# A change to a kernel

A Trainium2 kernel in Tile. Each change is traced through the code before it is run; then its result is given, and at the end why.

## The inputs

From the reference program:

~~~python
D_MODEL = 1024
BATCH = 1
SEQ = 1024
DEPTH = 1
N_HEADS = 8
N_KV_HEADS = 2
HEAD_DIM = 64
ATTN_WIDTH = N_HEADS * HEAD_DIM
CONV_CH = D_MODEL - ATTN_WIDTH
N_IDX_HEADS = 8
IDX_DIM = 64
TOPK_MAX = 256
CONV_K = 31
D_FF = 4 * D_MODEL
ROPE_THETA = 500000.0
Q_BLOCK = 128
EPS = 1e-6
SPLITS = (ATTN_WIDTH, N_KV_HEADS * HEAD_DIM, N_KV_HEADS * HEAD_DIM,
          N_IDX_HEADS * IDX_DIM, IDX_DIM, N_IDX_HEADS, 2 * CONV_CH)
D_IN = ATTN_WIDTH + 4 * N_KV_HEADS * HEAD_DIM // 2 + N_IDX_HEADS * IDX_DIM + IDX_DIM + N_IDX_HEADS + 2 * CONV_CH
kernel_name = "hybrid_dsa_conformer_adaln_layer"
_drawn_inputs = setup_inputs
def setup_inputs(seed: int = 0) -> dict:
    key = jax.random.key(seed)
    ks = jax.random.split(key, 20)
    f32 = jnp.float32
    nrm = lambda k, shp, s: jax.random.normal(k, shp, f32) * s
    x = jax.random.normal(ks[0], (BATCH, SEQ, D_MODEL), f32)
    c = jax.random.normal(ks[1], (BATCH, D_MODEL), f32)
    offset = jax.random.randint(ks[2], (BATCH, 1), 0, 1024, dtype=jnp.int32)
    positions = offset + jnp.arange(SEQ, dtype=jnp.int32)[None, :]
    return {
        "x": x,
        "c": c,
        "positions": positions,
        "w_ada": nrm(ks[3], (DEPTH, D_MODEL, 6 * D_MODEL), 0.5 * D_MODEL ** -0.5),
        "b_ada": nrm(ks[4], (DEPTH, 6 * D_MODEL), 0.01),
        "g_mix": 1.0 + nrm(ks[5], (DEPTH, D_MODEL), 0.02),
        "w_in": nrm(ks[6], (DEPTH, D_MODEL, D_IN), D_MODEL ** -0.5),
        "conv_w": nrm(ks[7], (DEPTH, CONV_K, CONV_CH), CONV_K ** -0.5),
        "conv_b": nrm(ks[8], (DEPTH, CONV_CH), 0.01),
        "conv_norm_g": 1.0 + nrm(ks[9], (DEPTH, CONV_CH), 0.02),
        "conv_norm_b": nrm(ks[10], (DEPTH, CONV_CH), 0.01),
        "w_out": nrm(ks[11], (DEPTH, D_MODEL, D_MODEL), D_MODEL ** -0.5),
        "g_mlp": 1.0 + nrm(ks[12], (DEPTH, D_MODEL), 0.02),
        "w_up": nrm(ks[13], (DEPTH, D_MODEL, D_FF), D_MODEL ** -0.5),
        "w_down": nrm(ks[14], (DEPTH, D_FF, D_MODEL), D_FF ** -0.5),
        "g_final": 1.0 + nrm(ks[15], (D_MODEL,), 0.02),
    }
def setup_inputs(seed=0):
    import zlib
    import numpy as np
    out = dict(_drawn_inputs(seed))
    spreads = {}
    factors = {'b_ada': 3.574,
     'g_mix': 8.0,
     'conv_b': 53.506,
     'conv_norm_g': 108.381,
     'conv_norm_b': 200.0,
     'g_mlp': 17.474,
     'g_final': 21.138}
    for name, (base, spread) in spreads.items():
        noise = np.random.default_rng([zlib.crc32(name.encode()), seed]).standard_normal(out[name].shape)
        drawn = base * np.exp(spread * noise) if base else spread * noise
        out[name] = __import__('jax').numpy.asarray(drawn.astype(out[name].dtype))
    for name, factor in factors.items():
        out[name] = (out[name] * factor).astype(out[name].dtype)
    return out
~~~

## The kernel

This version passes the check below. Parts that the changes do not touch are left out, as marked.

~~~python
from contextlib import ExitStack
from fractions import Fraction
import concourse.bass as bass
import concourse.tile as tile
from concourse import mybir
from concourse._compat import with_exitstack
from concourse.masks import make_identity
FT = mybir.dt.float32
FR = mybir.dt.float32r
BF = mybir.dt.bfloat16
I32 = mybir.dt.int32
U8 = mybir.dt.uint8
AF = mybir.ActivationFunctionType
OP = mybir.AluOpType
S = 1024
D = 1024
KD = D // 128
NB = S // 128
NH = 8
# ... lines 20 to 25 left out
NEG = -3.0e38
EXCL = -1.0e30
# ... lines 28 to 33 left out
C2 = _part(TWO_PI - C1, 21)
C3 = _part(TWO_PI - C1 - C2, 33)
C4 = TWO_PI - C1 - C2 - C3
INV_FREQ = [500000.0 ** (-j / 8.0) for j in range(8)]
@with_exitstack
def layer(ctx, tc, x, c, positions, w_ada, b_ada, g_mix, w_in, conv_w, conv_b,
          conv_norm_g, conv_norm_b, w_out, g_mlp, w_up, w_down, g_final, out, dump=None):
    nc = tc.nc
    V, A, P, T, SP = nc.vector, nc.scalar, nc.gpsimd, nc.tensor, nc.sync
    x, positions = x[0], positions[0]
    w_ada, w_in, conv_w, w_out, w_up, w_down = (a[0] for a in (w_ada, w_in, conv_w, w_out, w_up, w_down))
    out = out[0]
    def dbg(name, ap):
        if dump and name in dump:
            SP.dma_start(dump[name], ap)
    const = ctx.enter_context(tc.tile_pool(name="const", bufs=1))
    wpool = ctx.enter_context(tc.tile_pool(name="wpool", bufs=1))
# ... lines 51 to 58 stand in the diff
        return big.tile([128, 8, 512], FR, name="half", bufs=4)
    def bcast_row(src, off, n):
        return bass.AP(tensor=src.tensor, offset=src.offset + off, ap=[[0, 128], [1, n]])
    def mm3(ps, ah, al, bh, bl, first, last):
        T.matmul(ps, ah, bh, start=first, stop=False)
        T.matmul(ps, ah, bl, start=False, stop=False)
        T.matmul(ps, al, bh, start=False, stop=last)
# ... lines 66 to 73 stand in the diff
        v = raw[:, :nch * cols].rearrange("p (k n) -> p k n", k=nch)
        o = 0
        for s, n in srcs:
            SP.dma_start(v[:, :, o:o + n], s)
            o += n
# ... lines 79 to 88 stand in the diff
    cwT = const.tile([128, 4, CK], FT, name="cwT")
# ... lines 90 to 96 stand in the diff
                    fill=EXCL, base=0, channel_multiplier=1)
    half_c = const.tile([128, 8], FT, name="half_c")
    P.memset(half_c, -0.5)
    cond = const.tile([128, 8], FT, name="cond")
    condb, bada, gmix, gmlp = vT[:, 0:8], vT[:, 8:56], vT[:, 56:64], vT[:, 64:72]
    convb, cng, cnb = vT[:, 72:76], vT[:, 76:80], vT[:, 80:84]
    def rsqrt(dst, ms, tmp, n):
        P.tensor_tensor(dst, ms, half_c[:, :n], op=OP.pow)
        V.tensor_tensor(tmp, ms, dst, op=OP.mult)
# ... lines 106 to 128 stand in the diff
        A.activation(cond, condb, AF.Silu)
        posf = st.tile([8, 128], FT, name="posf")
        V.tensor_copy(posf, posi)
        tq = tp_tile()
        T.transpose(tq[:, 0, :8], posf, ident[:8, :8])
        posT = st.tile([128, 8], FT, name="posT")
        V.tensor_copy(posT, tq[:, 0, :8])
        ang = st.tile([128, NB, 8], FT, name="ang")
        for j in range(8):
            V.tensor_scalar(ang[:, :, j], posT, INV_FREQ[j], None, op0=OP.mult)
        m, mh, ml, rr = (st.tile([128, NB, 8], FT, name=n) for n in ("m", "mh", "ml", "rr"))
        def rint(dst, src, k):
            V.tensor_scalar(dst, src, k, MAGIC, op0=OP.mult, op1=OP.add)
            V.tensor_scalar(dst, dst, MAGIC, None, op0=OP.subtract)
        def take(n, k):
            V.scalar_tensor_tensor(rr, n, -float(k), rr, op0=OP.mult, op1=OP.add)
        rint(m, ang, float(1 / (TWO_PI * 2048)))
        rint(mh, m, 1.0 / 512)
        V.tensor_scalar(mh, mh, 512.0, None, op0=OP.mult)
# ... lines 148 to 154 left out
        take(m, C1)
        take(m, C2)
        take(mh, 2048 * C3)
        take(ml, 2048 * C3)
        take(m, C3 + C4)
        take(mh, 2048 * C4)
        take(ml, 2048 * C4)
        V.tensor_scalar(rr, rr, 3.1415925, -3.1415925, op0=OP.min, op1=OP.max)
        A.activation(sn[:, :, 0:8], rr, AF.Sin)
        A.activation(ml, rr, AF.Abs)
        V.tensor_scalar(ml, ml, -1.0, 1.5707963267948966, op0=OP.mult, op1=OP.add)
        A.activation(cs[:, :, 0:8], ml, AF.Sin)
        V.tensor_copy(sn[:, :, 8:16], sn[:, :, 0:8])
        V.tensor_copy(cs[:, :, 8:16], cs[:, :, 0:8])
        tw = tp_tile()
        for j in range(4):
            T.transpose(tw[:, j, :CK], cwr[:, j * 128:(j + 1) * 128], ident[:CK, :CK])
# ... lines 172 to 178 stand in the diff
            col = slice(g0, g0 + 4)
            V.tensor_scalar(ms[:, col], ms[:, col], 1.0 / D, EPS, op0=OP.mult, op1=OP.add)
            rsqrt(rs[:, col], ms[:, col], tmp1[:, col], 4)
        for b in range(NB):
            V.tensor_scalar(xs[b], xs[b], rs[:, b:b + 1], None, op0=OP.mult)
            for q in range(2):
                t = tp_tile()
                for j in range(4):
                    k = 4 * q + j
                    T.transpose(t[:, j, :], xs[b][:, k * 128:(k + 1) * 128], ident)
# ... lines 189 to 199 stand in the diff
        V.scalar_tensor_tensor(a1, a1, 1.0, gmix, op0=OP.add, op1=OP.mult)
        for hf in range(2):
            hT[hf] = (half_tile(), half_tile())
        for k in range(KD):
            xk = xT[:, k, :]
            V.tensor_scalar(xk, xk, a1[:, k:k + 1], sh1[:, k:k + 1], op0=OP.mult, op1=OP.add)
            for hf in range(2):
                hi, lo = hT[hf]
                A.activation(hi[:, k, :], xk[:, hf * 512:(hf + 1) * 512], AF.Copy)
                (V if (k + hf) % 2 == 0 else P).tensor_tensor(
                    lo[:, k, :], xk[:, hf * 512:(hf + 1) * 512], hi[:, k, :].bitcast(FT), op=OP.subtract)
        for k in range(KD):
            dbg("hT", xT[:, k, :]) if k == 0 else None
    def hblk(b, k, s):
        return hT[b // 4][s][:, k, (b % 4) * 128:(b % 4 + 1) * 128]
    att = ctx.enter_context(ExitStack())
    at = att.enter_context(tc.tile_pool(name="att", bufs=1, reuse_waits="tile"))
    def win(c0, n, k0, nk):
        return w_in[k0 * 128:(k0 + nk) * 128, c0:c0 + n].rearrange("(k p) n -> p k n", p=128)
    kk = [at.tile([128, 4, 192], FT, name="kk", tag="glu", bufs=2) for _ in range(2)]
    vv = at.tile([128, NB, 128], FT, name="vv")
    wi = at.tile([128, NB, 8], FT, name="wi", bufs=1)
    pieces = []
# ... lines 223 to 237 stand in the diff
        cb = cs[:, b0:b0 + nb, :] if nb > 1 else cs[:, b0, None, :].to_broadcast([128, heads, 16])
        sb = sn[:, b0:b0 + nb, :] if nb > 1 else sn[:, b0, None, :].to_broadcast([128, heads, 16])
        V.tensor_tensor(ta, n16, cb, op=OP.mult)
        V.tensor_tensor(tb_, n16, sb, op=OP.mult)
        V.tensor_tensor(n16[:, :, 0:8], ta[:, :, 0:8], tb_[:, :, 8:16], op=OP.subtract)
        V.tensor_tensor(n16[:, :, 8:16], ta[:, :, 8:16], tb_[:, :, 0:8], op=OP.add)
    def rtmp(n):
        return (at.tile([128, 8, 16], FT, name="ra", bufs=1)[:, :n, :],
                at.tile([128, 8, 16], FT, name="rb", bufs=1)[:, :n, :])
    def stack_keys(col, tag):
        hi, lo = (at.tile([128, S], FR, name="keys", tag=tag, bufs=4) for _ in range(2))
        for g0 in (0, 4):
            kt = kk[g0 // 4]
            rope(kt[:, :, col:col + 16], g0, 4, 1, *rtmp(4))
            src = kt[:, :, None, col:col + 64].to_broadcast([128, 4, 2, 64])
            nh = at.tile([128, 4, 2, 64], FR, name="nh", tag="pt", bufs=4)
            nl = at.tile([128, 4, 2, 64], FR, name="nl", tag="pt", bufs=4)
            V.tensor_copy(nh, src)
            V.tensor_tensor(nl, src, nh.bitcast(FT), op=OP.subtract)
            for n, dst in ((nh, hi), (nl, lo)):
                t = tp_tile(FR)
                for i in range(4):
                    T.transpose(t[:, i, :], n[:, i, :, :], identr)
                A.copy(dst[:, g0 * 128:(g0 + 4) * 128], t.bitcast(FT).rearrange("p a b -> p (a b)"))
        return hi, lo
    kih, kil = stack_keys(128, "y")
    ks = [stack_keys(64 * g, "ks") for g in range(2)]
    def split_heads(src, nh):
        qs = at.tile([128, 8, 2, 64], FR, name="qs", bufs=1)
        v = src.rearrange("p (h d) -> p h d", d=64)
        A.activation(qs[:, :nh, 0, :], v, AF.Copy)
        V.tensor_tensor(qs[:, :nh, 1, :], v, qs[:, :nh, 0, :].bitcast(FT), op=OP.subtract)
        qT = []
        for h0 in range(0, nh, 4):
            t = tp_tile(FR)
            for i in range(4):
                T.transpose(t[:, i, :], qs[:, h0 + i, :, :], identr)
            qq = at.tile([128, 4, 128], FR, name="qT", bufs=3)
            (A.copy if h0 == 0 else V.tensor_copy)(qq, t.bitcast(FT))
            qT += [qq[:, i, :] for i in range(4)]
        return qT
    def spans(n):
        return [(0, n)] if n <= 512 else [(0, n // 2), (n // 2, n // 2)]
# ... lines 281 to 317 stand in the diff
        for k0 in (0, 4):
            h, l = load_w([(win(1352 + 128 * j, 128, k0, 4), 128), (win(1864 + 128 * j, 128, k0, 4), 128)], 4, 256)
            w += [(h[:, i, :], l[:, i, :]) for i in range(4)]
        gl = at.tile([128, CK - 1 + S], FT, name="glu", bufs=2)
        glus[j] = gl
        P.memset(gl[:, 0:CK - 1], 0.0)
        for hf in range(2):
            ph, pl = hT[hf]
            pa, pg = mm_tile(), mm_tile()
            for o, p in ((128, pg), (0, pa)):
# ... lines 328 to 334 stand in the diff
        y = at.tile([128, S], FT, name="y", tag="y", bufs=4)
        ych[j] = y
        gl = glus[j]
        V.tensor_scalar(y, gl[:, 0:S], cwT[:, j, 0:1], convb[:, j:j + 1], op0=OP.mult, op1=OP.add)
        for tap in range(1, CK):
            V.scalar_tensor_tensor(y, gl[:, tap:tap + S], cwT[:, j, tap:tap + 1], y, op0=OP.mult, op1=OP.add)
        dbg(f"y{j}", y)
# ... lines 342 to 358 stand in the diff
            T.matmul(ps, ones, acc[:, s * 512:(s + 1) * 512], start=True, stop=True)
            V.tensor_tensor(dst[:, s * 512:(s + 1) * 512], ps, dst[:, s * 512:(s + 1) * 512], op=OP.add)
    def ada_col(part, dst):
        acc = ada_part(part)
        ps = mm_tile(8)
        for k in range(KD):
            T.matmul(ps[:, k:k + 1], acc[:, k * 128:(k + 1) * 128], ones[:, 0:1], start=True, stop=True)
        V.tensor_tensor(dst, ps, bada[:, part * 8:part * 8 + 8], op=OP.add)
    bias = {0: caus[:, 128:256], 1: caus}
    bits = const.tile([128, 8], I32, name="bits")
    flag = const.tile([128, 8], I32, name="flag")
# ... lines 370 to 382 stand in the diff
        V.tensor_scalar(bits[:, cols], flag[:, cols], -(1 << 30), None, op0=OP.bitwise_xor)
        for bit in range(30, -1, -1):
            for b in bs:
                L = (b + 1) * 128
                col = slice(b, b + 1)
                sj = at.tile([128, S], U8, name="sj", bufs=1)[:, :L]
                A.activation(sj, score[b], AF.Sign, bias=bits[:, col].bitcast(FT), accum_out=cnt[:, col])
                V.tensor_scalar(flag[:, col], cnt[:, col], float(2 * TOPK - 1 - L), float(1 << bit),
# ... lines 391 to 396 stand in the diff
            thr = thrs[:, col]
            V.tensor_scalar(thr, bits[:, col].bitcast(FT), -1.0, None, op0=OP.mult)
            count(b, thr, OP.is_gt, cnt)
            V.tensor_scalar(cnt[:, col], cnt[:, col], float(TOPK), 5.9604652e-08, op0=OP.is_ge, op1=OP.mult)
            V.tensor_scalar(thr2[:, col], thr, -1.0, None, op0=OP.mult)
            V.tensor_tensor(thr2[:, col], thr2[:, col], thr, op=OP.max)
            V.scalar_tensor_tensor(thr, thr2[:, col], cnt[:, col], thr, op0=OP.mult, op1=OP.add)
            count(b, thr, OP.is_gt, cnt)
            V.tensor_scalar(cnt[:, col], cnt[:, col], -1.0, float(TOPK), op0=OP.mult, op1=OP.add)
            e = at.tile([128, S], BF, name="e", tag="pt", bufs=4)[:, :L]
            r = at.tile([128, S], FT, name="r", tag="qs", bufs=1)[:, :L]
            V.tensor_scalar(e, score[b], thr, None, op0=OP.is_equal)
            V.tensor_tensor_scan(r, e, e, 0.0, op0=OP.add, op1=OP.bypass)
            V.scalar_tensor_tensor(e, r, cnt[:, col], e, op0=OP.is_gt, op1=OP.mult)
            V.scalar_tensor_tensor(e, score[b], thr, e, op0=OP.is_lt, op1=OP.add)
# ... lines 412 to 425 stand in the diff
            kh, kl = ks[h // 4]
            sb = at.tile([128, S], FT, name="sb", bufs=3)[:, :L]
# ... lines 428 to 434 stand in the diff
                                       op1=OP.max, accum_out=mx[:, i:i + 1])
            if len(sp) == 2:
                V.tensor_tensor(mx[:, 0:1], mx[:, 0:1], mx[:, 1:2], op=OP.max)
            V.tensor_scalar(mx[:, 2:3], mx[:, 0:1], -0.125, None, op0=OP.mult)
            A.activation(sb, sb, AF.Exp, bias=mx[:, 2:3], scale=0.125, accum_out=rsum[:, h:h + 1])
            for i0 in range(0, b + 1, 4):
                ni = min(4, b + 1 - i0)
                t = tp_tile()
                for i in range(ni):
                    T.transpose(t[:, i, :], sb[:, (i0 + i) * 128:(i0 + i + 1) * 128], ident)
                pt = at.tile([128, 4, 128], FT, name="pt", tag="pt", bufs=4)
                A.copy(pt[:, :ni, :], t[:, :ni, :])
                for i in range(ni):
                    T.matmul(po[:, h * 64:(h + 1) * 64], pt[:, i, :],
                             vv[:, i0 + i, 64 * (h // 4):64 * (h // 4) + 64],
                             start=(i0 + i == 0), stop=(i0 + i == b))
        rinv = at.tile([128, 8], FT, name="rinv", bufs=2)
        V.reciprocal(rinv, rsum)
        o = at.tile([128, 512], FT, name="o", tag="qn", bufs=2)
        V.tensor_tensor(o.rearrange("p (h d) -> p h d", d=64), po.rearrange("p (h d) -> p h d", d=64),
                        rinv[:, :, None].to_broadcast([128, 8, 64]), op=OP.mult)
        dbg(f"o{b}", o)
        t = tp_tile()
        for i in range(4):
            T.transpose(t[:, i, :], o[:, i * 128:(i + 1) * 128], ident)
        put(mix[b // 4], slice(0, 4), b, t)
    def put(pair, ks_, b, t):
        hi, lo = pair
        cols = slice((b % 4) * 128, (b % 4 + 1) * 128)
        A.copy(hi[:, ks_, cols], t)
        V.tensor_tensor(lo[:, ks_, cols], t, hi[:, ks_, cols].bitcast(FT), op=OP.subtract)
    def conv_norm(b):
        t = tp_tile()
        for j in range(4):
            T.transpose(t[:, j, :], ych[j][:, b * 128:(b + 1) * 128], ident)
        st6 = at.tile([128, 6], FT, name="st6", bufs=2)
        mv = at.tile([128, 4], FT, name="mv", bufs=2)
        V.bn_stats(st6, t.rearrange("p a b -> p (a b)"))
        V.bn_aggr(mv[:, 0:2], st6)
        V.tensor_scalar(mv[:, 1:2], mv[:, 1:2], EPS, None, op0=OP.add)
        rsqrt(mv[:, 2:3], mv[:, 1:2], mv[:, 3:4], 1)
        yn = at.tile([128, 4, 128], FT, name="yn", tag="qn", bufs=2)
        V.tensor_scalar(yn, t, mv[:, 0:1], mv[:, 2:3], op0=OP.subtract, op1=OP.mult)
        t = tp_tile()
        ys = at.tile([128, 4, 128], FT, name="ys", tag="pt", bufs=4)
        for j in range(4):
# ... lines 481 to 524 stand in the diff
        mh_, ml_ = mix[hf]
        x2 = {}
        for b in range(4):
            x2[b] = at.tile([128, D], FT, name="x2", tag="y", bufs=4)
            SP.dma_start(x2[b], x[(4 * hf + b) * 128:(4 * hf + b + 1) * 128, :])
        for n0 in range(4):
            w = []
            for k0 in (0, 4):
                h, l = load_w([(w_out[k0 * 128:(k0 + 4) * 128, n0 * 256:(n0 + 1) * 256]
                                .rearrange("(k p) n -> p k n", p=128), 256)], 4, 256)
                w += [(h[:, i, :], l[:, i, :]) for i in range(4)]
            cols = slice(n0 * 256, (n0 + 1) * 256)
            for b in range(4):
                ps = mm_tile(256)
                for k in range(KD):
                    mm3(ps, mh_[:, k, b * 128:(b + 1) * 128], ml_[:, k, b * 128:(b + 1) * 128], *w[k],
                        k == 0, k == KD - 1)
                tm = at.tile([128, 256], FT, name="tm2", tag="pt", bufs=4)
                V.tensor_tensor(tm, ps, gt1[:, cols], op=OP.mult)
                V.tensor_tensor(x2[b][:, cols], x2[b][:, cols], tm, op=OP.add)
        h2T[hf] = (half_tile(), half_tile())
        for b in range(4):
            bb = 4 * hf + b
            SP.dma_start(x2_d[bb * 128:(bb + 1) * 128, :], x2[b])
            dbg(f"x2{bb}", x2[b])
            jk = at.tile([128, S], U8, name="sj", bufs=1)
            q4 = at.tile([128, 4], FT, name="q4", bufs=2)
            A.activation(jk, x2[b], AF.Square, accum_out=q4[:, 0:1])
            V.tensor_scalar(q4[:, 1:2], q4[:, 0:1], 1.0 / D, EPS, op0=OP.mult, op1=OP.add)
            rsqrt(q4[:, 2:3], q4[:, 1:2], q4[:, 3:4], 1)
            V.tensor_scalar(x2[b], x2[b], q4[:, 2:3], None, op0=OP.mult)
            for q in range(2):
                t = tp_tile()
                hr = at.tile([128, 4, 128], FT, name="hr", tag="pt", bufs=4)
                for j in range(4):
                    k = 4 * q + j
                    T.transpose(t[:, j, :], x2[b][:, k * 128:(k + 1) * 128], ident)
# ... lines 562 to 578 stand in the diff
        w = []
        for k0 in (0, 4):
            h, l = load_w([(w_up[k0 * 128:(k0 + 4) * 128, f0:f0 + 256].rearrange("(k p) n -> p k n", p=128), 256)],
                          4, 256)
            w += [(h[:, i, :], l[:, i, :]) for i in range(4)]
        uh, ul, wd = {}, {}, {}
        for fc in range(2):
            uh[fc] = ml_.tile([128, S], FR, name="uh", bufs=3)
# ... lines 587 to 598 stand in the diff
                A.copy(uh[fc][:, cols], rl)
                V.tensor_tensor(ul[fc][:, cols], rl, uh[fc][:, cols].bitcast(FT), op=OP.subtract)
# ... lines 601 to 606 stand in the diff
                cols = slice(s * 512, (s + 1) * 512)
                for fc in range(2):
                    r = slice(b * 128, (b + 1) * 128)
                    mm3(ps, uh[fc][:, r], ul[fc][:, r], wd[fc][0][:, cols], wd[fc][1][:, cols], fc == 0, fc == 1)
                if fg == 0:
                    A.copy(acc[b][:, cols], ps)
                else:
                    V.tensor_tensor(acc[b][:, cols], ps, acc[b][:, cols], op=OP.add)
            if fg == NG - 1:
                xr = ml_.tile([128, D], FT, name="xr", bufs=2)
                SP.dma_start(xr, x2_d[b * 128:(b + 1) * 128, :])
                V.tensor_tensor(acc[b], acc[b], gt2, op=OP.mult)
                V.tensor_tensor(acc[b], acc[b], xr, op=OP.add)
                q4 = ml_.tile([128, 4], FT, name="q4", bufs=2)
                A.activation(xr, acc[b], AF.Square, accum_out=q4[:, 0:1])
                V.tensor_scalar(q4[:, 1:2], q4[:, 0:1], 1.0 / D, EPS, op0=OP.mult, op1=OP.add)
                rsqrt(q4[:, 2:3], q4[:, 1:2], q4[:, 3:4], 1)
                V.scalar_tensor_tensor(acc[b], acc[b], q4[:, 2:3], gfin, op0=OP.mult, op1=OP.mult)
                SP.dma_start(out[b * 128:(b + 1) * 128, :], acc[b])
_INS = ["x", "c", "positions", "w_ada", "b_ada", "g_mix", "w_in", "conv_w", "conv_b", "conv_norm_g",
        "conv_norm_b", "w_out", "g_mlp", "w_up", "w_down", "g_final"]
def kernel(**inputs):
# ... lines 629 to 637 left out
    args.append(nc.dram_tensor("out_0_dram", (1, S, D), FT, kind="ExternalOutput").ap())
# ... lines 639 to 642 left out
~~~

## The check

Each version is built for the chip and then run in the instruction-level simulator with its race detector on. The run must end, and the outputs must be finite and agree with the reference within bounds. A version can fail by a data race, a semaphore race, a deadlock, NaN or inf, wrong values, a read of memory that it has not written, or a refusal by the build. The simulator fills memory that was never written with NaN and refuses most reads of bytes that still belong to an earlier tile. Tile gives a tile its slot at its first write; tiles of one tag take their slots in the order in which the code first writes them, while other ready work may be reordered; a deadlock over slots is found when the kernel is built.

## Change 1, to the kernel above

~~~diff
--- before.py
+++ after.py
@@ -51,8 +51,10 @@
     big = ctx.enter_context(tc.tile_pool(name="big", bufs=1))
     dram = ctx.enter_context(tc.tile_pool(name="dram", bufs=1, space=bass.MemoryType.DRAM))
     psum = ctx.enter_context(tc.tile_pool(name="psum", bufs=1, space=bass.MemoryType.PSUM))
-    def mm_tile(n=512, dt=FT):
-        return psum.tile([128, n], dt, name="mm", bufs=5)
+    def mm_tile(n=512):
+        return psum.tile([128, n], FT, name="mm", bufs=3)
+    def mc_tile(n=512):
+        return psum.tile([128, n], FT, name="mc", bufs=2)
     def tp_tile(dt=FT):
         return psum.tile([128, 4, 128], dt, name="tp", bufs=2)
     def half_tile():
@@ -66,8 +68,9 @@
     def split_w(raw, n, lo_engine=None):
         hi = wpool.tile([128, 1024], FR, name="whi", bufs=4)
         lo = wpool.tile([128, 1024], FR, name="wlo", bufs=4)
-        A.activation(hi[:, :n], raw[:, :n], AF.Copy)
-        (lo_engine or P).tensor_tensor(lo[:, :n], raw[:, :n], hi[:, :n].bitcast(FT), op=OP.subtract)
+        with tc.high_priority(offset=3000):
+            A.activation(hi[:, :n], raw[:, :n], AF.Copy)
+            (lo_engine or P).tensor_tensor(lo[:, :n], raw[:, :n], hi[:, :n].bitcast(FT), op=OP.subtract)
         return hi, lo
     def load_w(srcs, nch, cols, lo_engine=None):
         raw = wpool.tile([128, 1024], FT, name="wraw", bufs=2)
@@ -79,10 +82,8 @@
         hi, lo = split_w(raw, nch * cols, lo_engine)
         return (hi[:, :nch * cols].rearrange("p (k n) -> p k n", k=nch),
                 lo[:, :nch * cols].rearrange("p (k n) -> p k n", k=nch))
-    ident = const.tile([128, 128], FT, name="ident")
-    make_identity(nc, ident)
     identr = const.tile([128, 128], FR, name="identr")
-    V.tensor_copy(identr, ident)
+    ident = identr.bitcast(FT)
     ones = const.tile([128, 128], FT, name="ones")
     P.memset(ones, 1.0)
     vT = const.tile([128, 84], FT, name="vT")
@@ -90,7 +91,6 @@
     cs = const.tile([128, NB, 16], FT, name="cs")
     sn = const.tile([128, NB, 16], FT, name="sn")
     modT = const.tile([128, 32], FT, name="modT")
-    gt1 = const.tile([128, D], FT, name="gt1", tag="row", bufs=1)
     caus = const.tile([128, 256], BF, name="caus")
     P.memset(caus, 0.0)
     P.affine_select(caus[:, 128:256], caus[:, 128:256], pattern=[[-1, 128]], compare_op=OP.is_ge,
@@ -106,23 +106,27 @@
         V.tensor_tensor(tmp, tmp, dst, op=OP.mult)
         V.tensor_scalar(tmp, tmp, -0.5, 1.5, op0=OP.mult, op1=OP.add)
         V.tensor_tensor(dst, dst, tmp, op=OP.mult)
+    q_d = dram.tile([S, 512], FT, name="q_d")
+    qi_d = dram.tile([S, 512], FT, name="qi_d")
+    x2_d = dram.tile([S, D], FT, name="x2_d")
     hT = {}
     with tc.tile_pool(name="start", bufs=1, reuse_waits="tile") as st:
+        idf = st.tile([128, 128], FT, name="idf")
+        make_identity(nc, idf)
+        V.tensor_copy(identr, idf)
         rows = st.tile([84, 128], FT, name="rows")
         cwr = st.tile([CK, CCH], FT, name="cwr")
         posi = st.tile([8, 128], I32, name="posi")
-        xs = [st.tile([128, D], FT, name="xs", bufs=4) for _ in range(NB)]
+        xs = [st.tile([128, D], FT, name="xs", bufs=8) for _ in range(NB)]
         SP.dma_start(rows[0:8], c.rearrange("o (k p) -> (o k) p", p=128))
         SP.dma_start(posi, positions.rearrange("(k p) -> k p", p=128))
-        for b in range(4):
+        for b in range(NB):
             SP.dma_start(xs[b], x[b * 128:(b + 1) * 128, :])
         r0 = 8
         for a, n in ((b_ada, 48), (g_mix, 8), (g_mlp, 8), (conv_b, 4), (conv_norm_g, 4), (conv_norm_b, 4)):
             A.dma_start(rows[r0:r0 + n], a.rearrange("o (k p) -> (o k) p", p=128))
             r0 += n
         A.dma_start(cwr, conv_w)
-        for b in range(4, NB):
-            SP.dma_start(xs[b], x[b * 128:(b + 1) * 128, :])
         tv = tp_tile()
         T.transpose(tv[:, 0, :84], rows, ident[:84, :84])
         V.tensor_copy(vT, tv[:, 0, :84])
@@ -172,7 +176,7 @@
         V.tensor_copy(cwT, tw[:, :, :CK])
         xT = st.tile([128, KD, S], FT, name="xT")
         ms, rs, tmp1 = (st.tile([128, 8], FT, name=n) for n in ("ms", "rs", "tmp1"))
-        junk = st.tile([128, D], BF, name="junk")
+        junk = st.tile([128, D], U8, name="junk")
         for b in range(NB):
             A.activation(junk, xs[b], AF.Square, accum_out=ms[:, b:b + 1])
         for g0 in (0, 4):
@@ -189,11 +193,13 @@
                 (V.tensor_copy if q else A.copy)(xT[:, 4 * q:4 * q + 4, b * 128:(b + 1) * 128], t)
         pa = mm_tile()
         for k in range(KD):
-            wa = st.tile([128, 2 * D], FT, name="wa", bufs=4)
-            A.dma_start(wa, w_ada[k * 128:(k + 1) * 128, 0:2 * D])
-            for j in range(16):
-                T.matmul(pa[:, j:j + 1], wa[:, j * 128:(j + 1) * 128], cond[:, k:k + 1],
-                         start=(k == 0 and j == 0), stop=(k == KD - 1 and j == 15), skip_group_check=True)
+            for part in range(2):
+                wa = st.tile([128, D], FT, name="wa", bufs=6)
+                SP.dma_start(wa, w_ada[k * 128:(k + 1) * 128, part * D:(part + 1) * D])
+                for i in range(8):
+                    j = 8 * part + i
+                    T.matmul(pa[:, j:j + 1], wa[:, i * 128:(i + 1) * 128], cond[:, k:k + 1],
+                             start=(k == 0 and j == 0), stop=(k == KD - 1 and j == 15), skip_group_check=True)
         V.tensor_tensor(modT[:, 0:16], pa[:, 0:16], bada[:, 0:16], op=OP.add)
         sh1 = modT[:, 0:8]
         a1 = modT[:, 8:16]
@@ -223,15 +229,16 @@
     for k0, nk in ((0, 3), (3, 3), (6, 2)):
         h, l = load_w([(win(512, 256, k0, nk), 256), (win(1280, 72, k0, nk), 72)], nk, 328, V if k0 < 6 else P)
         pieces += [(h[:, i, :], l[:, i, :]) for i in range(nk)]
-    for g0 in (0, 4):
-        ps = [mm_tile(328) for _ in range(4)]
+    for g0, gn in ((0, 3), (3, 3), (6, 2)):
+        ps = [mm_tile(328) for _ in range(gn)]
         for k in range(KD):
-            for i in range(4):
+            for i in range(gn):
                 mm3(ps[i], hblk(g0 + i, k, 0), hblk(g0 + i, k, 1), *pieces[k], k == 0, k == KD - 1)
-        for i in range(4):
-            A.copy(kk[g0 // 4][:, i, 0:128], ps[i][:, 0:128])
+        for i in range(gn):
+            kt = kk[(g0 + i) // 4][:, (g0 + i) % 4, :]
+            A.copy(kt[:, 0:128], ps[i][:, 0:128])
             V.tensor_copy(vv[:, g0 + i, :], ps[i][:, 128:256])
-            A.copy(kk[g0 // 4][:, i, 128:192], ps[i][:, 256:320])
+            A.copy(kt[:, 128:192], ps[i][:, 256:320])
             V.tensor_scalar(wi[:, g0 + i, :], ps[i][:, 320:328], float(NH ** -0.5), None, op0=OP.mult)
     def rope(v3, b0, nb, heads, ta, tb_):
         n16 = v3
@@ -281,37 +288,41 @@
     order = [7, 6, 5, 4, 3, 2]
     score = {b: at.tile([128, S], FT, name="sb", bufs=3)[:, :(b + 1) * 128] if b > 5 else
              at.tile([128, (b + 1) * 128], FT, name=f"score{b}") for b in order}
-    for g in range(2):
-        w = []
-        for k0 in (0, 4):
-            h, l = load_w([(win(768 + 256 * g, 256, k0, 4), 256)], 4, 256)
-            w += [(h[:, i, :], l[:, i, :]) for i in range(4)]
-        for b in order:
-            ps = mm_tile(256)
-            for k in range(KD):
-                mm3(ps, hblk(b, k, 0), hblk(b, k, 1), *w[k], k == 0, k == KD - 1)
-            qn = at.tile([128, 512], FT, name="qn", bufs=2)[:, :256]
-            A.copy(qn, ps)
-            rope(qn.rearrange("p (h d) -> p h d", d=64)[:, :, 0:16], b, 1, 4, *rtmp(4))
-            qT = split_heads(qn, 4)
-            for i in range(4):
-                wcol = wi[:, b, 4 * g + i:4 * g + i + 1]
-                for s0, n in spans((b + 1) * 128):
-                    ps = mm_tile(n)
-                    T.matmul(ps, qT[i], kih[:, s0:s0 + n], start=True, stop=False)
-                    T.matmul(ps, qT[i], kil[:, s0:s0 + n], start=False, stop=True)
-                    rl = at.tile([128, 512], FT, name="rl", tag="pt", bufs=4)[:, :n]
-                    A.activation(rl, ps, AF.Relu, scale=0.125)
-                    sc = score[b][:, s0:s0 + n]
-                    if g == 0 and i == 0:
-                        V.tensor_scalar(sc, rl, wcol, None, op0=OP.mult)
-                    else:
-                        V.scalar_tensor_tensor(sc, rl, wcol, sc, op0=OP.mult, op1=OP.add)
-            if g == 1:
-                d = score[b][:, b * 128:(b + 1) * 128]
-                P.affine_select(d, d, pattern=[[-1, 128]], compare_op=OP.is_ge, fill=NEG, base=0,
-                                channel_multiplier=1)
-                dbg(f"score{b}", score[b])
+    def proj_heads(c0, blocks, dst):
+        for g in range(2):
+            w = []
+            for k0 in (0, 4):
+                h, l = load_w([(win(c0 + 256 * g, 256, k0, 4), 256)], 4, 256)
+                w += [(h[:, i, :], l[:, i, :]) for i in range(4)]
+            for b in blocks:
+                ps = mm_tile(256)
+                for k in range(KD):
+                    mm3(ps, hblk(b, k, 0), hblk(b, k, 1), *w[k], k == 0, k == KD - 1)
+                qe = at.tile([128, 512], FT, name="qe", tag="fe", bufs=2)[:, :256]
+                A.copy(qe, ps)
+                rope(qe.rearrange("p (h d) -> p h d", d=64)[:, :, 0:16], b, 1, 4, *rtmp(4))
+                SP.dma_start(dst[b * 128:(b + 1) * 128, 256 * g:256 * g + 256], qe)
+    def load_heads(src, b):
+        qn = at.tile([128, 512], FT, name="qn", bufs=2)
+        SP.dma_start(qn, src[b * 128:(b + 1) * 128, :])
+        return split_heads(qn, 8)
+    def index_scores(b):
+        qT = load_heads(qi_d, b)
+        for h in range(NH):
+            for s0, n in spans((b + 1) * 128):
+                ps = mc_tile(n)
+                T.matmul(ps, qT[h], kih[:, s0:s0 + n], start=True, stop=False)
+                T.matmul(ps, qT[h], kil[:, s0:s0 + n], start=False, stop=True)
+                rl = at.tile([128, 512], FT, name="rl", tag="pt", bufs=4)[:, :n]
+                A.activation(rl, ps, AF.Relu, scale=0.125)
+                sc = score[b][:, s0:s0 + n]
+                if h == 0:
+                    V.tensor_scalar(sc, rl, wi[:, b, h:h + 1], None, op0=OP.mult)
+                else:
+                    V.scalar_tensor_tensor(sc, rl, wi[:, b, h:h + 1], sc, op0=OP.mult, op1=OP.add)
+        d = score[b][:, b * 128:(b + 1) * 128]
+        P.affine_select(d, d, pattern=[[-1, 128]], compare_op=OP.is_ge, fill=NEG, base=0, channel_multiplier=1)
+        dbg(f"score{b}", score[b])
     ych, glus = {}, {}
     def glu_chunk(j):
         w = []
@@ -328,7 +339,7 @@
                 for k in range(KD):
                     h, l = w[k]
                     mm3(p, h[:, o:o + 128], l[:, o:o + 128], ph[:, k, :], pl[:, k, :], k == 0, k == KD - 1)
-            sg = at.tile([128, 512], FT, name="sg", tag="pt", bufs=4)
+            sg = at.tile([128, 512], FT, name="sg", tag="fe", bufs=2)
             A.activation(sg, pg, AF.Sigmoid)
             V.tensor_tensor(gl[:, CK - 1 + hf * 512:CK - 1 + (hf + 1) * 512], pa, sg, op=OP.mult)
     def conv_chunk(j):
@@ -342,17 +353,14 @@
     def ada_part(part):
         acc = at.tile([128, D], FT, name="acc", tag="y", bufs=4)
         for k in range(KD):
-            wa = wpool.tile([128, D], FT, name="wraw", bufs=2)
+            wa = acc if k == 0 else at.tile([128, D], FT, name="wa", tag="y" if k % 2 else "sb",
+                                            bufs=4 if k % 2 else 3)
             SP.dma_start(wa, w_ada[k * 128:(k + 1) * 128, part * D:(part + 1) * D])
-            if k == 0:
-                P.tensor_scalar(acc, wa, cond[:, 0:1], None, op0=OP.mult)
-            else:
-                tm = at.tile([128, D], FT, name="tm", tag="y", bufs=4)
-                P.tensor_scalar(tm, wa, cond[:, k:k + 1], None, op0=OP.mult)
-                P.tensor_tensor(acc, acc, tm, op=OP.add)
+            P.tensor_scalar(wa, wa, cond[:, k:k + 1], None, op0=OP.mult)
+            if k:
+                P.tensor_tensor(acc, acc, wa, op=OP.add)
         return acc
-    def ada_row(part, dst, pool, tag):
-        acc = ada_part(part)
+    def ada_row(part, dst, acc):
         SP.dma_start(dst, bcast_row(b_ada, part * D, D))
         for s in range(2):
             ps = mm_tile()
@@ -370,13 +378,13 @@
     cnt = const.tile([128, 8], FT, name="cnt")
     thrs = const.tile([128, 8], FT, name="thrs")
     thr2 = const.tile([128, 8], FT, name="thr2")
-    def topk(bs):
+    def count(b, thr, op, dst):
+        jk = at.tile([128, S], U8, name="jk", bufs=1)[:, :(b + 1) * 128]
+        V.tensor_scalar(jk, score[b], thr, 0.0, op0=op, op1=OP.add, accum_out=dst[:, b:b + 1])
+    def search(bs):
         n = len(bs)
         c0 = bs[-1]
         cols = slice(c0, c0 + n)
-        def count(b, thr, op, dst):
-            jk = at.tile([128, S], U8, name="jk", bufs=1)[:, :(b + 1) * 128]
-            V.tensor_scalar(jk, score[b], thr, 0.0, op0=op, op1=OP.add, accum_out=dst[:, b:b + 1])
         for b in bs:
             count(b, 0.0, OP.is_ge, cnt)
         V.tensor_scalar(flag[:, cols], cnt[:, cols], float(TOPK), -1.0, op0=OP.is_lt, op1=OP.mult)
@@ -391,6 +399,7 @@
                                 op0=OP.is_lt, op1=OP.mult)
                 V.scalar_tensor_tensor(bits[:, col], bits[:, col], (1 << (bit - 1)) if bit else 0, flag[:, col],
                                        op0=OP.bitwise_xor, op1=OP.bitwise_xor)
+    def select(bs):
         for b in bs:
             L = (b + 1) * 128
             col = slice(b, b + 1)
@@ -412,14 +421,10 @@
             bt = at.tile([128, L], BF, name=f"bias{b}") if b > 5 else score[b].bitcast(BF)[:, :L]
             V.tensor_scalar(bt, e, EXCL, None, op0=OP.mult)
             bias[b] = bt
-    q_d = dram.tile([S, 512], FT, name="q_d")
-    x2_d = dram.tile([S, D], FT, name="x2_d")
     mix = {}
     def attention(b):
         L = (b + 1) * 128
-        qn = at.tile([128, 512], FT, name="qn", bufs=2)
-        SP.dma_start(qn, q_d[b * 128:(b + 1) * 128, :])
-        qT = split_heads(qn, 8)
+        qT = load_heads(q_d, b)
         po = psum.tile([128, 512], FT, name="po")
         rsum = at.tile([128, 8], FT, name="rsum", bufs=2)
         for h in range(NH):
@@ -428,7 +433,7 @@
             mx = at.tile([128, 4], FT, name="mx", bufs=4)
             sp = spans(L)
             for i, (s0, n) in enumerate(sp):
-                ps = mm_tile(n)
+                ps = mc_tile(n)
                 T.matmul(ps, qT[h], kh[:, s0:s0 + n], start=True, stop=False)
                 T.matmul(ps, qT[h], kl[:, s0:s0 + n], start=False, stop=True)
                 V.tensor_tensor_reduce(sb[:, s0:s0 + n], ps, bias[b][:, s0:s0 + n], 1.0, NEG, op0=OP.add,
@@ -481,44 +486,37 @@
             T.transpose(t[:, j, :], yn[:, j, :], ident)
             A.activation(ys[:, j, :], t[:, j, :], AF.Silu, bias=cnb[:, j:j + 1], scale=cng[:, j:j + 1])
         put(mix[b // 4], slice(4, 8), b, ys)
-    def q_proj():
-        for g in range(2):
-            w = []
-            for k0 in (0, 4):
-                h, l = load_w([(win(256 * g, 256, k0, 4), 256)], 4, 256)
-                w += [(h[:, i, :], l[:, i, :]) for i in range(4)]
-            for b in range(NB):
-                ps = mm_tile(256)
-                for k in range(KD):
-                    mm3(ps, hblk(b, k, 0), hblk(b, k, 1), *w[k], k == 0, k == KD - 1)
-                qn = at.tile([128, 512], FT, name="qn", bufs=2)[:, :256]
-                A.copy(qn, ps)
-                rope(qn.rearrange("p (h d) -> p h d", d=64)[:, :, 0:16], b, 1, 4, *rtmp(4))
-                SP.dma_start(q_d[b * 128:(b + 1) * 128, 256 * g:256 * g + 256], qn)
+    sh2, a2 = modT[:, 16:24], modT[:, 24:32]
+    proj_heads(768, order, qi_d)
+    for b in order:
+        index_scores(b)
     glu_chunk(0)
+    search([7, 6])
+    acc_g = ada_part(2)
+    ada_col(3, sh2)
+    ada_col(4, a2)
+    V.scalar_tensor_tensor(a2, a2, 1.0, gmlp, op0=OP.add, op1=OP.mult)
+    conv_chunk(0)
     glu_chunk(1)
-    q_proj()
-    topk([7, 6])
-    conv_chunk(0)
     conv_chunk(1)
     glu_chunk(2)
     glu_chunk(3)
-    topk([5, 4])
-    topk([3, 2])
-    ada_row(2, gt1, const, "row")
-    ada_col(3, modT[:, 16:24])
-    ada_col(4, modT[:, 24:32])
-    sh2, a2 = modT[:, 16:24], modT[:, 24:32]
-    V.scalar_tensor_tensor(a2, a2, 1.0, gmlp, op0=OP.add, op1=OP.mult)
+    proj_heads(0, [7, 6, 5, 4, 3, 2, 1, 0], q_d)
+    select([7, 6])
+    search([5, 4])
+    mix[1] = (half_tile(), half_tile())
+    attention(7)
+    attention(6)
+    select([5, 4])
+    search([3, 2])
+    attention(5)
+    attention(4)
     conv_chunk(2)
     conv_chunk(3)
-    mix[1] = (half_tile(), half_tile())
-    for b in (7, 6, 5, 4):
-        attention(b)
-    for b in (7, 6, 5, 4):
-        conv_norm(b)
+    gt1 = at.tile([128, D], FT, name="gt1", tag="glu", bufs=2)
+    ada_row(2, gt1, acc_g)
     mix[0] = (half_tile(), half_tile())
-    for b in (3, 2, 1, 0):
+    for b in (7, 6, 5, 4, 3, 2, 1, 0):
         conv_norm(b)
     h2T = {}
     def out_proj(hf):
@@ -562,17 +560,27 @@
                     A.activation(hr[:, j, :], t[:, j, :], AF.Identity, bias=sh2[:, k:k + 1],
                                  scale=a2[:, k:k + 1])
                 put(h2T[hf], slice(4 * q, 4 * q + 4), bb, hr)
+    select([3, 2])
     out_proj(1)
     for b in (3, 2, 1, 0):
         attention(b)
     out_proj(0)
-    gt2 = const.tile([128, D], FT, name="gt2", tag="row", bufs=1)
-    ada_row(5, gt2, const, "row")
     att.close()
     ml_ = ctx.enter_context(tc.tile_pool(name="mlp", bufs=1, reuse_waits="tile"))
     gfin = ml_.tile([128, D], FT, name="gfin")
     SP.dma_start(gfin, bcast_row(g_final, 0, D))
     acc = {b: ml_.tile([128, D], FT, name=f"acc{b}") for b in range(NB)}
+    gt2 = ml_.tile([128, D], FT, name="gt2")
+    def gate2():
+        acc2 = ml_.tile([128, D], FT, name="acc2")
+        for k in range(KD):
+            wa = ml_.tile([128, D], FT, name="wa", tag="xr", bufs=2)
+            SP.dma_start(wa, w_ada[k * 128:(k + 1) * 128, 5 * D:6 * D])
+            if k:
+                V.scalar_tensor_tensor(acc2, wa, cond[:, k:k + 1], acc2, op0=OP.mult, op1=OP.add)
+            else:
+                V.tensor_scalar(acc2, wa, cond[:, 0:1], None, op0=OP.mult)
+        ada_row(5, gt2, acc2)
     NG = F_FF // 256
     for fg in range(NG):
         f0 = fg * 256
@@ -587,12 +595,12 @@
             ul[fc] = ml_.tile([128, S], FR, name="ul", bufs=3)
             for hf in (1, 0):
                 hh, hl = h2T[hf]
-                ps = mm_tile()
+                ps = mc_tile()
                 for k in range(KD):
                     wh, wl = w[k]
                     mm3(ps, wh[:, fc * 128:(fc + 1) * 128], wl[:, fc * 128:(fc + 1) * 128], hh[:, k, :], hl[:, k, :],
                         k == 0, k == KD - 1)
-                rl = ml_.tile([128, 512], FT, name="rl", bufs=3)
+                rl = ml_.tile([128, 512], FT, name="rl", bufs=2)
                 A.activation(rl, ps, AF.Relu)
                 V.tensor_tensor(rl, rl, rl, op=OP.mult)
                 cols = slice(hf * 512, (hf + 1) * 512)
@@ -601,6 +609,8 @@
         for fc in range(2):
             h, l = load_w([(w_down[f0 + fc * 128:f0 + (fc + 1) * 128, None, :], 1024)], 1, 1024)
             wd[fc] = (h[:, 0, :], l[:, 0, :])
+        if fg == 6:
+            gate2()
         for b in (4, 5, 6, 7, 0, 1, 2, 3):
             for s in range(2):
                 ps = mm_tile()
~~~

### Trace

1. Hunks in order.
 - PSUM: tag `mm` 5 to 3 slots, new tag `mc` with 2.
 - `split_w`: its two instructions sit inside `tc.high_priority(offset=3000)`.
 - `ident` becomes `identr.bitcast(FT)`; `idf` in pool `start` now feeds `identr`. `gt1` leaves `const`. `q_d`, `qi_d`, `x2_d` are made early.
 - `start`: `xs` 8 slots, `junk` U8, `wa` 6 half-width slots on SP.
 - k/v projection in groups of 3, 3, 2 blocks.
 - Index queries go through `proj_heads`, `qi_d`, `load_heads`, `index_scores`; tag `fe` is new and `sg` moves to it.
 - `ada_part` takes its scratch from tags `y` and `sb`; `ada_row` takes `acc`.
 - `topk` becomes `search` and `select`; the main order changes; `gt1` takes tag `glu`.
 - MLP: `gt2` and `acc2` in `mlp`, `rl` 2 slots, `gate2()` at `fg == 6`; up-projection uses `mc`.

2. PSUM: 3 + 2 + 2 (`tp`) + 1 (`po`) = 8 banks, and the Trainium skill gives 8. Does any code hold more than 3 `mm` tiles? The k/v loop holds `gn` = 3, 3, 2. `glu_chunk` holds `pa, pg`. The others hold one at a time. `mc` users hold one and can overlap a second. Closed.

3. SBUF, `const`: `ident` (512 B) and the row slot (4096 B) go. `att`: `fe` adds 2 x 2048 = 4096. Net during `att` is -512 B against a version that fitted.
 `start` per partition: `xs` 32768, `wa` 24576, `xT` 32768, `junk` 1024, `idf` 512, `rows` 512, `cwr` 2048, `posi` and `posf` 1024, small tiles about 1400, so about 96640. With `big` 65536, `wpool` 40960 and `const` about 3776 the sum is about 206.9 kB, against about 208 KiB. Lines 148 to 154 are left out, but the rest of that block is 256-byte tiles, and about 6 kB remain.
 `mlp`: 32 K acc, `gfin` 4, `gt2` 4, `acc2` 4, `xr` 8, `uh` 12, `ul` 12, `rl` 4, about 80 KiB, below `att`'s roughly 99 KiB. It fits.

4. Who writes `ident` before its first read? The view is taken before any write, yet `V.tensor_copy(identr, idf)` precedes `T.transpose(tv[:, 0, :84], rows, ident[:84, :84])` in the code, and it is the same tile, so the dependency is recorded. 0 and 1 survive rounding to `FR`. `cond` and `ones` are not touched.

5. `junk` in U8: squares of x are rounded or clipped there, but only `accum_out` is read. The Trainium skill's activation-table page says that the accumulator adds the fp32 results, so the output dtype does not enter. Value unchanged.

6. `wa` in `start`: for k = 0, part 0, i = 0, j = 0 has `start=True`; for part 1, j = 8..15 reads `wa[:, i*128...]`, columns 1024 onward of `w_ada`. Last: k = 7, j = 15 stops. One `start` clears the bank's bits; later columns overwrite at k = 0 and then add. This is correct under the Trainium skill's PSUM page.

7. k/v groups: `g0 = 3`, i = 1 gives block 4, `kk[1][:, 0, :]`; block 7 gives `kk[1][:, 3, :]`. All eight rows of the two tiles are written before `stack_keys` reads `kk[g0 // 4]`. Closed.

8. Index path: `proj_heads(768, order, qi_d)` writes columns 0:256 then 256:512 for blocks 7..2; `load_heads(qi_d, b)` reads exactly those rows and all 512 columns. `qi_d` is a pool tile, so the store-to-load order is tracked. Head h = 4g+i matches `wi[:, b, h:h + 1]`. h = 0 initialises `sc`; `affine_select` follows all heads. `split_heads(…, 8)` takes two `qT` slots of 3, and the next block waits for release. `proj_heads(0, [7..0], q_d)` covers all eight blocks that `attention` loads.

9. `ada_part`: k = 0 loads into `acc` and scales in place; k = 1 uses `y`, k = 2 `sb`, ..., k = 7 `y`. Each `wa` is loaded, scaled and added. The sums keep their order. Slots of `sb` (3): `score[7]` and `score[6]` hold two until `select([7, 6])`; `wa` rotates through the third, and each is released by `P.tensor_tensor(acc, acc, wa, …)`. No wait on `select` arises.

10. Tag `y`, 4 slots, in first-write order: `kih`, `kil`, `acc_g`, its `wa` 1, 3, 5, 7, `ada_col(3)`, `ada_col(4)`, y0, y1, y2, y3, then `x2`. `kih` and `kil` free after `index_scores(2)`, which needs nothing later. At `ada_col` time `acc_g`, `acc` and two `wa` fit. After y0, y1, y2 the four slots are `acc_g`, y0, y1, y2. Is y3 then stuck? `conv_chunk(3)` comes before `ada_row(2, gt1, acc_g)` in the code, and y0 to y2 are held until `conv_norm`.

11. y3 therefore needs `acc_g` to be released by later code. Its last readers are `T.matmul(ps, ones, acc[...])`, twice. They need `acc_g` complete (yes), `ones`, and `mm` slots. The preceding `mm` tiles belong to the glu chunks and `proj_heads(0, …)`, none of which needs y2 or y3: glu2 takes gl0's slot after conv 0, glu3 takes gl1's after conv 1. Two of three `mm` slots suffice even if the adds are delayed. These matmuls are ready work on another engine and may pass y3's blocked first write.

12. The adds into `gt1` need a `glu` slot. gl2 frees after conv 2, whose y2 has a slot, so the `gt1` DMA does not need y3 either. The chain is conv 2, `gt1`, adds; separately, matmuls release `acc_g`, then y3. No cycle, provided that the scheduler looks past the waiting instruction, which is the stated behaviour.

13. `half` tag, 4 slots: `hT` two pairs. Their last readers, `glu_chunk(3)` and `proj_heads(0, …)`, precede `mix[1]`. `mix[0]` is first written in `conv_norm(3)`. `h2T[1]` is written after the `n0` loop has finished with `mix[1]`; `h2T[0]` likewise after `mix[0]`. `attention(3..0)` fills rows 0:4 of `mix[0]` before `out_proj(0)`. `x2` needs all four `y` slots, and every `conv_norm` precedes it. Closed.

14. `search`/`select`: the columns of `bits`, `cnt`, `thrs` are separate per block, so `search([5, 4])` does not disturb 7, 6. Each `bias[b]` is made before its `attention(b)`: `select([3, 2])` precedes `attention(3)`, and blocks 1, 0 use `caus`. `thr`'s sources in `bits` are unchanged between the halves.

15. `gate2`: `wa` in tag `xr` (2 slots); `xr` proper is first used at `fg` = 15. `gt2` is written at `fg` = 6, before `V.tensor_tensor(acc[b], acc[b], gt2, …)` at 15. `ada_row` touches no `att` tile there. `wpool` has `whi` live 2 + 2 = 4, as its bufs allow. `rl` with 2 slots is used one at a time.

16. `high_priority` alters order only; both instructions read `raw` after its DMA, and slots of `whi`/`wlo` keep code order. Engines and operands are as before.

17. Nothing found fails. The riskiest access is y3's slot, held by `acc_g`; it is closed by the matmuls of `ada_row`, which depend on neither y3 nor `gt1`. The remaining risk is that slot wait at build time. The forecast is a pass.

Verdict before the run: it passes the check (chance of passing: 70 in 100).

### Result

The version deadlocked.

~~~text
DeadlockException: Deadlock detected!
Tile wa_9289 (needed by I-9290, InstDMACopy from kernel.py::578) is waiting for a slot of tag 'xr' of pool 'mlp' (bufs=2); all of that tag's slots are held by wa_9283, wa_9286.
Tile acc2_9282 (needed by I-9285, InstTensorScalarPtr from kernel.py::582) is waiting for a slot of tag 'acc2' (without tag= or offset=, a tile's tag is its name) of pool 'mlp' (bufs=1); all of that tag's slots are held by acc2_7471.
Tile uh_9516 (needed by I-9546, InstTensorCopy from kernel.py::607) is waiting for a slot of tag 'uh' (without tag= or offset=, a tile's tag is its name) of pool 'mlp' (bufs=3); all of that tag's slots are held by uh_9146, uh_9208, uh_9454.
Tile whi_9720 (needed by I-9722, InstActivation from kernel.py::72) is waiting for a slot of tag 'whi' (without tag= or offset=, a tile's tag is its name) of pool 'wpool' (bufs=4); all of that tag's slots are held by whi_9272, whi_9278, whi_9580, whi_9586.
Tile wraw_9854 (needed by I-9855, InstDMACopy from kernel.py::80) is waiting for a slot of tag 'wraw' (without tag= or offset=, a tile's tag is its name) of pool 'wpool' (bufs=2); all of that tag's slots are held by wraw_9718, wraw_9724.
If the tiles on a line above must be live at the same time, raise bufs= for their tag or give some of them another tag.
  line 649, in kernel: with tile.TileContext(nc) as tc:
~~~

## Trying a fix

The message's second line gives the root: `acc2_9282`, first written at `V.tensor_scalar(acc2, wa, cond[:, 0:1], ...)`, needs the one slot of tag `acc2` in pool `mlp`, held by `acc2_7471`. That holder is `acc[2]`: `name=f"acc{b}"` yields `acc2` at b = 2, and an untagged tile takes its name as tag. `acc[2]` is written at `fg == 0` and used until its final store at `fg` = 15, while change 1 has `gate2` request the slot at `fg == 6`. The first two `wa` tiles then stay in `xr`, so `wa_9289` waits; `uh`, `whi` and `wraw` back up behind. Both tiles must live together, so their tag needs a second slot or `gate2` its own tag. Renaming its tile supplies that without touching `acc[2]`. The printed `score{b}` and `bias{b}` names collide with no other printed name.

~~~diff
--- before.py
+++ after.py
@@ -573,5 +573,5 @@
     gt2 = ml_.tile([128, D], FT, name="gt2")
     def gate2():
-        acc2 = ml_.tile([128, D], FT, name="acc2")
+        acc2 = ml_.tile([128, D], FT, name="gacc")
         for k in range(KD):
             wa = ml_.tile([128, D], FT, name="wa", tag="xr", bufs=2)
~~~

With its own tag, the accumulator of `gate2` gets a free slot, so each `wa` is consumed and the two `xr` slots rotate. The pool grows by 4096 B per partition; step 3 already counted that separately in about 80 KiB, which with `const`, `big` and `wpool` stays near 192 kB of about 208 KiB. The deadlock may have hidden a race or wrong value elsewhere in this large change, since the simulator has not run it. A pass is likely. Chance of passing: 86 in 100.

The patched version passed the check.

The run confirms that the rename removes the deadlock and that the check finds no second fault behind it; on a chip the patched version was not run. The patch cures the fault for the check: it adds no order and keeps all of change 1, at the price of 4096 B per partition in `mlp`. Naming the eight accumulators apart would be another place to mend. The `acc2_9282` line is the message's third, counting "Deadlock detected!"; it is the second tile line.

## Why change 1 failed

The rule comes from the message: "without tag= or offset=, a tile's tag is its name". Two untagged tiles of one pool with equal names therefore share its slots, here one. Before the change nothing else in `mlp` asked for that tag: `ada_row(5, gt2, const, "row")` ran before `att.close()`, and its sum was the tile `acc` of pool `att` under tag `y`.

On a chip. The build stops while the instructions are being ordered, so no program exists and nothing reaches a chip.

The trace in hindsight. Step 15 went wrong. It checked the `wa` and `gt2` of `gate2`, but never asked which slot `name="acc2"` takes. Step 3 had already assumed the answer: it counts "32 K acc, `gfin` 4, `gt2` 4, `acc2` 4", eight accumulators plus a separate 4 KiB. With one shared slot the failing version's total is 76 KiB, not 80; the patched version's is the 80 that the step gives. Expanding `f"acc{b}"` over `range(NB)` gives `acc0` to `acc7`, and neither those tiles nor the new one carries a `tag=`. The collision was on the page.

Step 17's claim that nothing found fails rests on that gap. It named the wait for y3's slot as the riskiest access; the message lists no such wait, and the patched version keeps those lines and passes, so the conclusion of steps 10 to 12 stands for the build. Step 15's slot counts for `xr` and `whi` hold, but were no reason for a pass.

To carry over. When a change adds an untagged tile to a pool, expand the formatted names of the untagged tiles already in that pool and list the tags given there, since a tile whose tag equals the new name shares its slots. If every slot of that tag is held by a tile that stays live until a value derived from the new tile arrives, they wait on each other.
